# A change to a kernel

A Trainium2 kernel in Tile. Each change is traced through the code before it is run; then its result is given, and at the end why.

## The inputs

From the reference program:

~~~python
D_MODEL = 1024
BATCH = 1
SEQ = 512
DEPTH = 2
N_A_LAYERS = DEPTH // 2
N_B_LAYERS = DEPTH - N_A_LAYERS
M_EXPAND = 2
M_D_INNER = M_EXPAND * D_MODEL
M_HEADDIM = 64
M_HEADS = M_D_INNER // M_HEADDIM
M_GROUPS = 4
M_D_STATE = 128
M_D_CONV = 4
M_CHUNK = 128
M_CONV_DIM = M_D_INNER + 2 * M_GROUPS * M_D_STATE
M_IN_DIM = 2 * M_D_INNER + 2 * M_GROUPS * M_D_STATE + M_HEADS
SB_HEAD_DIM = 64
SB_HEADS = D_MODEL // SB_HEAD_DIM
SB_WIDTH = SB_HEADS * SB_HEAD_DIM
SB_BLOCK = 128
EPS = 1e-6
DEPTH_2 = 1
CHUNK = 64
PLE_DIM = 256
A_HEADS = 4
A_DK = 128
A_DV = 128
A_WIDTH = A_HEADS * A_DV
B_HEADS = 8
B_HD = 64
B_WIDTH = B_HEADS * B_HD
B_LEFT_CHUNKS = 8
B_BAND = (B_LEFT_CHUNKS + 1) * CHUNK
MAX_REL = 128
N_REL = 2 * MAX_REL + 1
D_FF = ((8 * D_MODEL // 3 + 255) // 256) * 256
IN_SIZES = (A_HEADS * A_DK, A_HEADS * A_DK, A_WIDTH, A_WIDTH,
            B_WIDTH, B_WIDTH, B_WIDTH,
            D_MODEL, D_MODEL)
D_IN = sum(IN_SIZES)
_drawn_inputs = setup_inputs
def setup_inputs(seed=0):
    out = dict(first_inputs(seed))
    for name, value in second_inputs(seed + 1).items():
        if name != "x":
            out[name + "_2"] = value
    return out
def setup_inputs(seed=0):
    import zlib
    import numpy as np
    out = dict(_drawn_inputs(seed))
    spreads = {}
    factors = {'ada_b': 4.221,
     'm_conv_b': 8.0,
     'm_d': 2.723,
     'm_norm_g': 3.727,
     'kv_ada_b': 8.0,
     'kv_norm_g': 7.299,
     'norm_mix_g_2': 7.525,
     'hgrn_onorm_g_2': 8.0,
     'attn_qnorm_g_2': 8.0,
     'attn_knorm_g_2': 8.0,
     'attn_rel_bias_2': 6.792,
     'norm_ffn_g_2': 7.11,
     'norm_ple_g_2': 64.0,
     'p_2': 3.873,
     'w_ple_gate_2': 5.779,
     'w_ple_proj_2': 3.864}
    for name, (base, spread) in spreads.items():
        noise = np.random.default_rng([zlib.crc32(name.encode()), seed]).standard_normal(out[name].shape)
        drawn = base * np.exp(spread * noise) if base else spread * noise
        out[name] = __import__('jax').numpy.asarray(drawn.astype(out[name].dtype))
    for name, factor in factors.items():
        out[name] = (out[name] * factor).astype(out[name].dtype)
    return out
~~~

## The kernel

This version passes the check below.

~~~python
from contextlib import ExitStack
import numpy as np
import concourse.bass as bass
import concourse.tile as tile
from concourse import mybir
from concourse._compat import with_exitstack
from concourse.masks import make_identity
F32 = mybir.dt.float32
F32R = mybir.dt.float32r
BF16 = mybir.dt.bfloat16
AF = mybir.ActivationFunctionType
ALU = mybir.AluOpType
AX = mybir.AxisListType
PSUM = bass.MemoryType.PSUM
DRAM = bass.MemoryType.DRAM
P = 128
T = 512
NT = T // P
D = 1024
KD = D // P
EPS = 1e-6
NEG = -1.0e30
PAR = [
    ("c", 8), ("norm_g", 16), ("ada_b", 48), ("kv_ada_b", 16), ("kv_norm_g", 8),
    ("m_conv_b", 24), ("m_conv_w", 96), ("m_norm_g", 16), ("final_g", 8),
    ("norm_mix_g_2", 8), ("hgrn_lb_logits_2", 4), ("hgrn_onorm_g_2", 1),
    ("norm_ffn_g_2", 8), ("norm_ple_g_2", 8), ("m_d", 16), ("qn", 1), ("kn", 1),
]
PCOL = {}
_c = 0
for _n, _w in PAR:
    PCOL[_n] = _c
    _c += _w
NPAR = _c
@with_exitstack
def tile_kernel(ctx: ExitStack, tc: tile.TileContext, a: dict, taps: dict = None):
    nc = tc.nc
    taps = taps or {}
    cnt = [0]
    def maker(pool):
        def mk(shape, dt=F32, tag=None, bufs=None):
            cnt[0] += 1
            kw = {} if bufs is None else {"bufs": bufs}
            return pool.tile(list(shape), dt, tag=tag, name=f"{tag}_{cnt[0]}", **kw)
        return mk
    con = maker(ctx.enter_context(tc.tile_pool(name="con", bufs=1)))
    wpl = maker(ctx.enter_context(tc.tile_pool(name="wpl", bufs=2)))
    slot = maker(ctx.enter_context(tc.tile_pool(name="slot", bufs=NSLOT)))
    sm = maker(ctx.enter_context(tc.tile_pool(name="sm", bufs=2)))
    psm = maker(ctx.enter_context(tc.tile_pool(name="psm", bufs=4, space=PSUM)))
    psx = maker(ctx.enter_context(tc.tile_pool(name="psx", bufs=4, space=PSUM)))
    phase = ExitStack()
    ypl = maker(phase.enter_context(tc.tile_pool(name="ypl", bufs=2)))
    dr = maker(ctx.enter_context(tc.tile_pool(name="dr", bufs=1, space=DRAM)))
    V, A_, G, TE = nc.vector, nc.scalar, nc.gpsimd, nc.tensor
    def S(dt=F32):
        return slot([P, T], dt, tag="s")
    def MM():
        return psm([P, T], F32, tag="mm")
    def PX():
        return psx([P, T], F32, tag="px")
    def tap(name, tiles):
        if name in taps:
            for j, t in enumerate(tiles):
                nc.sync.dma_start(taps[name][j * P:(j + 1) * P, :], t)
    ident = con([P, P], F32, "ident")
    make_identity(nc, ident)
    ones = con([P, P], F32, "ones")
    G.memset(ones, 1.0)
    mhalf = con([P, 8], F32, "mhalf")
    G.memset(mhalf, -0.5)
    up = con([P, P], F32, "up")
    G.memset(up, 1.0)
    G.affine_select(out=up, in_=up, pattern=[[1, P]], compare_op=ALU.is_ge, fill=0.0,
                    base=0, channel_multiplier=-1)
    identb = con([P, P], BF16, "identb")
    V.tensor_copy(identb, ident)
    negm = con([P, P], BF16, "negm")
    G.memset(negm, 0.0)
    G.affine_select(out=negm, in_=negm, pattern=[[-1, P]], compare_op=ALU.is_gt, fill=NEG,
                    base=0, channel_multiplier=1)
    par = con([P, NPAR], F32, "par")
    nc.sync.dma_start(par, a["par"])
    def pc(name, j=0, n=1):
        return par[:, PCOL[name] + j:PCOL[name] + j + n]
    pri, last_mm = [0], [None]
    loaded, ready = {}, {}
    def preload(name, nb, kb):
        raw = wpl([P, 1024], F32, tag="raw")
        nc.sync.dma_start(raw, a[name][nb, kb])
        loaded[name, nb, kb] = raw
    def split_panel(name, nb, kb):
        with ExitStack() as st:
            if (name, nb, kb) in ready:
                return ready[name, nb, kb]
            if pri[0]:
                st.enter_context(tc.high_priority(offset=pri[0]))
            if (name, nb, kb) not in loaded:
                preload(name, nb, kb)
            raw = loaded[name, nb, kb]
            hi = wpl([P, 1024], F32R, tag="hi")
            lo = wpl([P, 1024], F32R, tag="lo")
            A_.copy(hi, raw)
            V.tensor_tensor(lo, raw, hi.bitcast(F32), ALU.subtract)
        return hi, lo
    def mm3(out, wh, wl, xh, xl, start, stop):
        TE.matmul(out, wh, xh, start=start, stop=False)
        TE.matmul(out, wh, xl, start=False, stop=False)
        last_mm[0] = TE.matmul(out, wl, xh, start=False, stop=stop).ins
    def fm(name, blocks, xs, consume, group=1, kbs=None):
        w, kt, nw = (a[name], *PANEL.get(name, (4, 256)))
        kbs = range(w.shape[1]) if kbs is None else kbs
        blocks = list(blocks)
        sets = [blocks[:group]] + [[b] for b in blocks[group:]]
        per = nw // P
        for st in sets:
            ps = None
            for kb in kbs:
                pan = [split_panel(name, nb, kb) for nb in st]
                if ps is None:
                    ps = [[MM() for _ in range(per)] for _ in st]
                if len(st) > 1:
                    order = [(k, i, n) for k in range(kt) for i in range(len(st)) for n in range(per)]
                else:
                    order = [(k, 0, n) for n in range(per) for k in range(kt)]
                for k, i, n in order:
                    kk = (kb - kbs[0]) * kt + k
                    o = k * nw + n * P
                    hi, lo = pan[i]
                    last = kb == kbs[-1] and k == kt - 1
                    mm3(ps[i][n], hi[:, o:o + P], lo[:, o:o + P], xs[kk][0], xs[kk][1], kk == 0, last)
                    if last:
                        consume(st[i] * per + n, ps[i][n])
                        yield
    def go(*gens):
        for g in gens:
            for _ in g:
                pass
    def step(gen, n=1):
        for _ in range(n):
            next(gen, None)
    def mix(a_, b_, na, nb):
        live = [a_, b_]
        while live:
            for g, n in ((a_, na), (b_, nb)):
                if g in live:
                    for _ in range(n):
                        try:
                            next(g)
                        except StopIteration:
                            live.remove(g)
                            break
    def tm(name, nb, xs, consume):
        w = a[name]
        KB = w.shape[1]
        ps = None
        for kb in range(KB):
            hi, lo = split_panel(name, nb, kb)
            if ps is None:
                ps = [MM() for _ in range(NT)]
            for t in range(NT):
                for k in range(2):
                    kk = kb * 2 + k
                    sl = slice(t * P, (t + 1) * P)
                    wh, wl = hi[:, k * T:(k + 1) * T], lo[:, k * T:(k + 1) * T]
                    xh, xl = xs[kk]
                    TE.matmul(ps[t], xh[:, sl], wh, start=kk == 0, stop=False)
                    TE.matmul(ps[t], xh[:, sl], wl, start=False, stop=False)
                    TE.matmul(ps[t], xl[:, sl], wh, start=False, stop=kk == 2 * KB - 1)
                if kb == KB - 1:
                    consume(t, ps[t])
            yield
    def split(x):
        hi, lo = S(F32R), S(F32R)
        A_.copy(hi, x)
        V.tensor_tensor(lo, x, hi.bitcast(F32), ALU.subtract)
        return hi, lo
    def split_scaled(x, col):
        hi, lo = S(F32R), S(F32R)
        A_.activation(hi, x, AF.Copy, scale=col)
        V.scalar_tensor_tensor(lo, x, col, hi.bitcast(F32), ALU.mult, ALU.subtract)
        return hi, lo
    def rsqrt_cols(ssq, n, width, pre=None):
        v = sm([P, 64], F32, tag="st_v")[:, :width]
        if pre is None:
            V.tensor_scalar(v, ssq, 1.0 / n, EPS, ALU.mult, ALU.add)
        else:
            V.tensor_tensor(v, ssq, pre, ALU.mult)
            V.tensor_scalar(v, v, 1.0 / n, EPS, ALU.mult, ALU.add)
        r = sm([P, 64], F32, tag="st_r")[:, :width]
        t = sm([P, 64], F32, tag="st_t")[:, :width]
        if width <= 8:
            G.tensor_tensor(r, v, mhalf[:, :width], ALU.pow)
        else:
            A_.activation(t, v, AF.Sqrt)
            V.reciprocal(r, t)
        V.tensor_tensor(t, r, r, ALU.mult)
        V.scalar_tensor_tensor(t, t, -0.5, v, ALU.mult, ALU.mult)
        V.scalar_tensor_tensor(r, t, 1.5, r, ALU.add, ALU.mult)
        return r
    def col_sums(ps_cols, acc):
        for t in range(NT):
            TE.matmul(ps_cols[:, t:t + 1], acc[:, t * P:(t + 1) * P], ones[:, 0:1],
                      start=True, stop=True)
    def row_cols(ps):
        row = S()
        A_.copy(row[0:1], ps[0:1])
        ps = PX()
        for t in range(NT):
            TE.transpose(ps[:, t:t + 1], row[0:1, t * P:(t + 1) * P], ident[0:1, 0:1])
        return ps
    def rows(r):
        dg = S()
        for t in range(NT):
            V.tensor_scalar(dg[:, t * P:(t + 1) * P], ident, r[:, t:t + 1], None, ALU.mult)
        ps = PX()
        TE.matmul(ps, ones, dg, start=True, stop=True)
        return ps
    def sq_more(acc, x, scale=1.0):
        s = S()
        A_.activation(s, x, AF.Square, scale=scale)
        if acc is None:
            return s
        V.tensor_tensor(acc, acc, s, ALU.add)
        return acc
    def rms_rows(acc):
        pst = PX()
        col_sums(pst, acc)
        r = rsqrt_cols(pst[:, 0:NT], D, NT)
        return rows(r)
    def rms_sb(acc):
        ps = rms_rows(acc)
        rb = S()
        V.tensor_copy(rb, ps)
        return rb
    ct = con([P, KD], F32, "ct")
    cth = con([P, KD], F32, "cth")
    A_.activation(cth, pc("c", 0, 8), AF.Tanh, scale=0.5)
    V.tensor_scalar(cth, cth, 0.5, 0.5, ALU.mult, ALU.add)
    V.tensor_tensor(ct, cth, pc("c", 0, 8), ALU.mult)
    ada = con([P, 64], F32, "ada")
    def ada_panel(nb, kb):
        raw = wpl([P, 1024], F32, tag="araw")
        nc.sync.dma_start(raw, a["w_ada"][nb, kb])
        return raw
    def ada_bias(nb):
        j = nb * 4
        if j < 24:
            return pc("ada_b", j, 4)
        if j < 40:
            return pc("kv_ada_b", j - 24, 4)
        return pc("ada_b", 24 + j - 40, 4)
    def ada_sum(nb, ws, npe=0):
        acc = S()
        ps = PX()
        nv = KD - npe
        for kk in range(nv):
            if kk == 0:
                V.tensor_scalar(acc, ws(kk), ct[:, 0:1], None, ALU.mult)
            else:
                V.scalar_tensor_tensor(acc, ws(kk), ct[:, kk:kk + 1], acc, ALU.mult, ALU.add)
            if kk % 2 == 1:
                yield
        if npe:
            for kk in range(nv, KD):
                TE.matmul(ps[0:1], ct[:, kk:kk + 1], ws(kk), start=kk == nv, stop=False)
            TE.matmul(ps[0:1], ones[:, 0:1], acc, start=False, stop=True)
            yield
            ps = row_cols(ps)
        else:
            col_sums(ps, acc)
        V.tensor_tensor(ada[:, nb * 4:nb * 4 + 4], ps[:, 0:4], ada_bias(nb), ALU.add)
        yield
    def ada_blocks(*nbs):
        for nb in nbs:
            raws = {}
            def ws(kk):
                if kk % 2 == 0:
                    raws[0] = ada_panel(nb, kk // 2)
                return raws[0][:, kk % 2 * T:kk % 2 * T + T]
            yield from ada_sum(nb, ws)
    xT = []
    for k in range(KD):
        t = S()
        nc.sync.dma_start(t, a["xT"][k * P:(k + 1) * P, :])
        xT.append(t)
    first = {}
    for nb in range(4):
        first[nb] = []
        for kk in range(KD):
            t = S()
            nc.sync.dma_start(t, a["w_ada"][nb, kk // 2, :, kk % 2 * T:kk % 2 * T + T])
            first[nb].append(t)
        if nb == 0:
            preload("w_xbc", 2, 0)
            preload("w_xbc", 0, 0)
    NH = 32
    na = con([P, NH], F32, "na")
    G.dma_start(na, a["a_log"].to_broadcast([P, NH]))
    h = []
    g0 = con([P, KD], F32, "g0")
    with tc.manual_schedule():
        ps = PX()
        for k in range(KD):
            sq = S()
            A_.activation(sq, xT[k], AF.Square)
            TE.matmul(ps[0:1], ones[:, 0:1], sq, start=k == 0, stop=k == KD - 1)
        sums = [ada_sum(nb, lambda kk, nb=nb: first[nb][kk], 4) for nb in range(4)]
        step(sums[0], 2)
        cols = row_cols(ps)
        step(sums[0])
        rb = rows(rsqrt_cols(cols[:, 0:NT], D, NT))
        ts = [S() for _ in range(KD)]
        for nb in range(4):
            if nb < 3:
                step(sums[nb + 1], 2)
            for k in (2 * nb, 2 * nb + 1):
                V.tensor_tensor(ts[k], xT[k], rb, ALU.mult)
            go(sums[nb])
            for k in (2 * nb, 2 * nb + 1):
                V.scalar_tensor_tensor(g0[:, k:k + 1], ada[:, 2 * k:2 * k + 1], 1.0,
                                       pc("norm_g", k), ALU.add, ALU.mult)
            for k in (2 * nb, 2 * nb + 1):
                t = ts[k]
                A_.activation(t, t, AF.Identity, scale=g0[:, k:k + 1],
                              bias=ada[:, 2 * k + 1:2 * k + 2])
                h.append(split(t))
                if nb == 0:
                    key = ("w_xbc", 2 - 2 * k, 0)
                    ready[key] = split_panel(*key)
            if nb < 3:
                step(sums[nb + 1])
            if nb == 1:
                A_.activation(na, na, AF.Exp)
    def gain(name, j0, scale0, tag):
        t = con([P, KD], F32, tag)
        for i in (0, 4):
            V.scalar_tensor_tensor(t[:, i:i + 4], ada[:, scale0 + i:scale0 + i + 4], 1.0,
                                   pc(name, j0 + i, 4), ALU.add, ALU.mult)
        return t
    rbx = S()[:8]
    G.dma_start(rbx[:, 0:257], a["rel"])
    rbc = con([8, 1], F32, "rbc")
    V.tensor_copy(rbc, rbx[:, 256:257])
    V.tensor_scalar(rbx[:, 0:257], rbx[:, 0:257], rbc, None, ALU.subtract)
    V.memset(rbx[:, 257:], 0.0)
    rbd = dr([8, T], F32, tag="rbd")
    G.dma_start(rbd, rbx)
    hv = rbd.rearrange("h w -> (h w)")
    cw = con([P, 96], F32, "cw")
    V.tensor_scalar(cw, pc("m_conv_w", 0, 96), 0.5, None, ALU.mult)
    cb = con([P, 24], F32, "cb")
    V.tensor_scalar(cb, pc("m_conv_b", 0, 24), 0.5, None, ALU.mult)
    hp = con([NH, 1], F32, "hp")
    G.dma_start(hp, a["dt_bias"])
    acd = dr([NH, T], F32, tag="acd")
    acT = con([P, NT, NH], F32, "acT")
    ldT = con([P, NT, NH], F32, "ldT")
    def mamba_dt():
        dtp = MM()
        hi, lo = split_panel("w_dt", 0, 0)
        for k in range(KD):
            mm3(dtp, hi[:, k * P:(k + 1) * P], lo[:, k * P:(k + 1) * P], h[k][0], h[k][1],
                k == 0, k == KD - 1)
        zf = S()[:NH]
        V.tensor_scalar(zf, dtp[:NH], hp, None, ALU.add)
        pz = PX()
        for c in range(NT):
            TE.transpose(pz[:, c * NH:(c + 1) * NH], zf[:, c * P:(c + 1) * P], ident[:NH, :NH])
        w = [S() for _ in range(2)]
        z, u, q1, sx, s2, dt_ = [w[i // 4][:, i % 4 * P:i % 4 * P + P] for i in range(6)]
        V.tensor_copy(z, pz[:, 0:NT * NH])
        A_.activation(u, z, AF.Abs)
        A_.activation(u, u, AF.Exp, scale=-1.0)
        V.tensor_scalar(q1, u, 2.0, None, ALU.add)
        V.reciprocal(q1, q1)
        V.tensor_tensor(sx, u, q1, ALU.mult)
        V.tensor_tensor(s2, sx, sx, ALU.mult)
        V.tensor_scalar(q1, s2, 1.0 / 15, None, ALU.mult)
        for c in (13, 11, 9, 7, 5, 3):
            V.scalar_tensor_tensor(q1, q1, 1.0 / c, s2, ALU.add, ALU.mult)
        V.scalar_tensor_tensor(q1, q1, 1.0, sx, ALU.add, ALU.mult)
        V.tensor_scalar(s2, z, 0.0, None, ALU.max)
        V.scalar_tensor_tensor(dt_, q1, 2.0, s2, ALU.mult, ALU.add)
        av = u
        V.scalar_tensor_tensor(av.rearrange("p (c h) -> p c h", c=NT), dt_.rearrange("p (c h) -> p c h", c=NT),
                               -1.0, na.unsqueeze(1).to_broadcast([P, NT, NH]), ALU.mult, ALU.mult)
        pa = PX()
        for c in range(NT):
            TE.matmul(pa[:NH, c * P:(c + 1) * P], av[:, c * NH:(c + 1) * NH], up, start=True, stop=True)
        ar = S()[:NH]
        A_.copy(ar, pa[:NH])
        G.dma_start(acd, ar)
        pb = PX()
        TE.matmul(pb[:, 0:P], up, av, start=True, stop=True)
        ld = ldT.rearrange("p c h -> p (c h)")
        V.tensor_scalar(ld, dt_, 2.0 ** -60, None, ALU.max)
        A_.activation(ld, ld, AF.Ln)
        V.tensor_tensor(ld, ld, z, ALU.min)
        V.tensor_copy(acT.rearrange("p c h -> p (c h)"), pb[:, 0:P])
    def mamba_proj(g, out):
        xsT = ypl([P, NT, T], F32, tag="xsT", bufs=2)
        Y = ypl([P, 4, T], F32, tag="Y", bufs=2)
        BT = S()
        out.update(xsT=xsT, Y=Y, BT=BT)
        def conv(j, ps):
            jj = j % 6
            ch = g * 4 + jj if jj < 4 else (16 + g if jj == 4 else 20 + g)
            u, x = S(), S()
            A_.copy(x, ps)
            A_.activation(u, x, AF.Identity, bias=cb[:, ch:ch + 1], scale=cw[:, 72 + ch:73 + ch])
            for i in (1, 2, 3):
                w = cw[:, (3 - i) * 24 + ch:(3 - i) * 24 + ch + 1]
                V.scalar_tensor_tensor(u[:, i:], x[:, :T - i], w, u[:, i:], ALU.mult, ALU.add)
            th = S()
            A_.activation(th, u, AF.Tanh)
            V.scalar_tensor_tensor(u, th, 1.0, u, ALU.add, ALU.mult)
            out[jj] = u
            if jj < 4:
                A_.activation(Y[:, jj], u, AF.Copy, scale=pc("m_d", g * 4 + jj))
            if jj < 5:
                pt = PX()
                for c in range(NT):
                    TE.transpose(pt[:, c * P:(c + 1) * P], u[:, c * P:(c + 1) * P], ident)
                if jj < 4:
                    A_.copy(xsT[:, :, jj * P:(jj + 1) * P], pt.rearrange("p (c f) -> p c f", c=NT))
                else:
                    A_.copy(BT, pt)
        yield from fm("w_xbc", [g * 3 + 2, g * 3, g * 3 + 1], h, conv, group=2 if g == 0 else 1)
    def mamba_ssd(g, pj):
        xsT, Y, BT, Bf, Cf = pj["xsT"], pj["Y"], pj["BT"], pj[4], pj[5]
        state = None
        for c in range(NT):
            cs = slice(c * P, (c + 1) * P)
            gp = PX()
            TE.matmul(gp[:, 0:P], Bf[:, cs], Cf[:, cs], start=True, stop=True)
            Gm = sm([P, P], F32, tag="Gm")
            V.tensor_tensor(Gm, gp[:, 0:P], up, ALU.mult)
            if c < 3:
                xw = S()
            Es, CEs, bcs = [], [], []
            for q in range(2):
                h0 = g * 8 + q * 4
                bc = ypl([P, 4, P], F32, tag="bc", bufs=4)
                G.dma_start(bc, acd[h0:h0 + 4, cs].unsqueeze(0).to_broadcast([P, 4, P]))
                E = S().rearrange("p (h t) -> p h t", h=4)
                for hh in range(4):
                    A_.activation(E[:, hh], bc[:, hh], AF.Relu, scale=-1.0,
                                  bias=acT[:, c, h0 + hh:h0 + hh + 1])
                for hh in range(4):
                    A_.activation(E[:, hh], E[:, hh], AF.Exp, scale=-1.0,
                                  bias=ldT[:, c, h0 + hh:h0 + hh + 1])
                V.tensor_tensor(E, E, Gm.unsqueeze(1).to_broadcast([P, 4, P]), ALU.mult)
                if c < 3:
                    we = sm([P, 4], F32, tag="we")
                    V.tensor_tensor(we, bc[:, :, P - 1], acT[:, c, h0:h0 + 4], ALU.subtract)
                    V.tensor_tensor(we, we, ldT[:, c, h0:h0 + 4], ALU.add)
                    A_.activation(we, we, AF.Exp)
                    fs = slice(q * 256, (q + 1) * 256)
                    V.tensor_tensor(xw[:, fs].rearrange("p (h d) -> p h d", h=4),
                                    xsT[:, c, fs].rearrange("p (h d) -> p h d", h=4),
                                    we.unsqueeze(2).to_broadcast([P, 4, 64]), ALU.mult)
                if c > 0:
                    A_.activation(bc, bc, AF.Exp)
                    CE = S().rearrange("p (h t) -> p h t", h=4)
                    V.tensor_tensor(CE, bc, Cf[:, cs].unsqueeze(1).to_broadcast([P, 4, P]), ALU.mult)
                    CEs.append(CE)
                Es.append(E)
                bcs.append(bc)
            py = PX()
            for j in range(4):
                for e in range(2):
                    hh = 2 * j + e
                    o = py[e * 64:(e + 1) * 64, j * P:(j + 1) * P]
                    TE.matmul(o, xsT[:, c, hh * 64:(hh + 1) * 64], Es[hh // 4][:, hh % 4],
                              start=True, stop=c == 0)
                if c > 0:
                    for e in range(2):
                        hh = 2 * j + e
                        o = py[e * 64:(e + 1) * 64, j * P:(j + 1) * P]
                        TE.matmul(o, state[:, hh * 64:(hh + 1) * 64], CEs[hh // 4][:, hh % 4],
                                  start=False, stop=True)
            V.tensor_tensor(Y[:, :, cs], Y[:, :, cs], py.rearrange("p (j t) -> p j t", j=4), ALU.add)
            if c < 3:
                pst = PX()
                TE.matmul(pst, BT[:, cs], xw, start=True, stop=True)
                ns = S()
                if c == 0:
                    A_.copy(ns, pst)
                else:
                    for q in range(2):
                        fs = slice(q * 256, (q + 1) * 256)
                        V.tensor_tensor(ns[:, fs].rearrange("p (h d) -> p h d", h=4),
                                        state[:, fs].rearrange("p (h d) -> p h d", h=4),
                                        bcs[q][:, :, P - 1:P].to_broadcast([P, 4, 64]), ALU.mult)
                    V.tensor_tensor(ns, ns, pst, ALU.add)
                state = ns
            yield
    def mamba_z(g, pj):
        def zc(j, ps):
            th = S()
            A_.activation(th, ps, AF.Tanh, scale=0.5)
            V.scalar_tensor_tensor(th, th, 1.0, ps, ALU.add, ALU.mult)
            pj["z", j % 4] = th
        yield from fm("w_z", range(g * 2, g * 2 + 2), h, zc)
    def mamba_norm(g, pj):
        Y = pj["Y"]
        yt = [Y[:, j] for j in range(4)]
        for j in range(4):
            V.scalar_tensor_tensor(yt[j], yt[j], 0.5, pj["z", j], ALU.mult, ALU.mult)
        acc = None
        for y in yt:
            acc = sq_more(acc, y)
        pst = PX()
        col_sums(pst, acc)
        r = rsqrt_cols(pst[:, 0:NT], 512, NT)
        rb = rows(r)
        pj["ym"] = []
        for j in range(4):
            V.scalar_tensor_tensor(yt[j], yt[j], pc("m_norm_g", g * 4 + j), rb, ALU.mult, ALU.mult)
            pj["ym"].append(split(yt[j]))
        tap(f"yn{g}", yt)
    def mamba_out(g, pj):
        def oc(j, ps):
            V.scalar_tensor_tensor(xT[j], ps, ada[:, 16 + j:17 + j], xT[j], ALU.mult, ALU.add)
            if g == 3:
                pj["sq"] = sq_more(pj.get("sq"), xT[j])
        yield from fm("w_mout", range(4), pj["ym"], oc, kbs=[g])
    pj = [{} for _ in range(4)]
    first = mamba_proj(0, pj[0])
    step(first, 4)
    mamba_dt()
    go(first)
    pri[0] = PRI
    for g in range(3):
        ssd = mamba_ssd(g, pj[g])
        ad = ada_blocks(*((4, 5), (6, 7), (8, 9))[g])
        nxt = mamba_proj(g + 1, pj[g + 1])
        if g > 0:
            out = mamba_out(g - 1, pj[g - 1])
        zg = mamba_z(g, pj[g])
        step(ssd)
        for i in range(6):
            step(nxt)
            if i == 2:
                step(ssd)
            step(ad)
        step(ssd)
        for i in range(4):
            if g > 0:
                step(out, 2)
            step(ad)
        go(ssd)
        go(zg, ad)
        mamba_norm(g, pj[g])
    pd = dr([D, T], F32, tag="pd")
    ph = []
    for k in range(2):
        t = S()
        nc.sync.dma_start(t, a["pT"][k * P:(k + 1) * P, :])
        ph.append(split(t))
    def ple_out(j, ps):
        s = S()
        A_.copy(s, ps)
        G.dma_start(pd[j * P:(j + 1) * P, :], s)
    ple = fm("w_ple_proj", range(2), ph, ple_out)
    ssd, zg, out = mamba_ssd(3, pj[3]), mamba_z(3, pj[3]), mamba_out(2, pj[2])
    for i in range(4):
        step(ssd)
        step(zg)
    step(out, 4)
    mamba_norm(3, pj[3])
    go(out)
    step(ple, PLE1)
    go(mamba_out(3, pj[3]))
    x1 = xT
    tap("x1", x1)
    phase.close()
    vpl = maker(ctx.enter_context(tc.tile_pool(name="vpl", bufs=8, reuse_waits="tile")))
    def VS():
        return vpl([P, T], F32, tag="vs")
    zeros = vpl([P, T], F32, tag="zeros", bufs=1)
    G.memset(zeros, 0.0)
    rst = vpl([P, T], F32, tag="rst", bufs=1)
    G.memset(rst, 1.0)
    G.memset(rst.rearrange("p (c t) -> p c t", c=NT)[:, :, 0:1], 0.0)
    def spill(tiles, tag):
        d = dr([len(tiles) * P, T], F32, tag=tag)
        for j, t in enumerate(tiles):
            G.dma_start(d[j * P:(j + 1) * P, :], t)
        return d
    def unspill(d, n):
        out = []
        for j in range(n):
            t = S()
            nc.sync.dma_start(t, d[j * P:(j + 1) * P, :])
            out.append(t)
        return out
    gk = gain("kv_norm_g", 0, 32, "gk")
    rb = rms_rows(pj[3]["sq"])
    with tc.issue_after(last_mm[0]):
        go(ple)
    hk, xr = [], []
    for k in range(KD):
        x = S()
        V.tensor_tensor(x, x1[k], rb, ALU.mult)
        xr.append(x)
        t = S()
        A_.activation(t, x, AF.Identity, scale=gk[:, k:k + 1], bias=ada[:, 24 + k:25 + k])
        hk.append(split(t))
    x1d = spill(x1, "x1d")
    vt = {}
    def vproj():
        for nb in range(2):
            def vc(t, ps, nb=nb):
                vt[t, nb] = VS()
                A_.copy(vt[t, nb], ps)
            yield from tm("w_v", nb, hk, vc)
    kf, qf, sz = {}, {}, {}
    def kc(j, ps):
        kf[j] = S()
        A_.copy(kf[j], ps)
    def qc(j, ps):
        qf[j] = S()
        A_.activation(qf[j], ps, AF.Copy, scale=0.125)
    def szc(j, ps):
        s = S()
        A_.activation(s, ps, AF.Sigmoid)
        V.tensor_tensor(s, s, ps, ALU.mult)
        sz[j] = s
    osb = []
    def sb_pair(pr):
        banks = [[(0, 3, 0)], [(1, 3, 0)], [(0, 0, 0), (0, 2, P)], [(1, 0, 0), (1, 2, P)],
                 [(0, 1, 0)], [(1, 1, 0)]]
        at = {}
        for bk in banks:
            ps = PX()
            for e, i, o in bk:
                n = (i + 1) * P
                hs_ = slice(e * 64, (e + 1) * 64)
                TE.matmul(ps[:, o:o + n], qf[pr][hs_, i * P:(i + 1) * P], kf[pr][hs_, 0:n],
                          start=True, stop=False)
                TE.matmul(ps[:, o + n - P:o + n], identb, negm, start=False, stop=True)
            w = bk[-1][2] + (bk[-1][1] + 1) * P
            sg = S()
            A_.activation(sg[:, :w], ps[:, :w], AF.Sigmoid)
            r = S()
            A_.activation(r[:, :w], ps[:, :w], AF.Sigmoid, scale=-1.0)
            for e, i, o in bk:
                n = (i + 1) * P
                seg = r[:, o:o + n]
                V.tensor_tensor_scan(seg[:, ::-1], seg[:, ::-1], zeros[:, :n], 1.0, ALU.mult, ALU.add)
            V.tensor_tensor(sg[:, :w - 1], sg[:, :w - 1], r[:, 1:w], ALU.mult)
            for e, i, o in bk:
                at[e, i] = (sg, o)
        po = PX()
        aT = {}
        for grp in ([(0, 0)], [(1, 0)], [(0, 1), (0, 3)], [(1, 1), (1, 3)], [(0, 2), (1, 2)]):
            pt = PX()
            o = 0
            s = S()
            for e, j in grp:
                aT[e, j] = (s, o)
                for i in range(j, NT):
                    src, so = at[e, i]
                    TE.transpose(pt[:, o:o + P], src[:, so + j * P:so + (j + 1) * P], ident)
                    o += P
            if grp[0][1] == 0:
                V.tensor_copy(s[:, :o], pt[:, :o])
            else:
                A_.copy(s[:, :o], pt[:, :o])
        for j in range(NT):
            n = (NT - j) * P
            for e in range(2):
                s, o = aT[e, j]
                TE.matmul(po[e * 64:(e + 1) * 64, j * P:], vt[j, pr // 4][:, pr % 4 * P + e * 64:pr % 4 * P + (e + 1) * 64],
                          s[:, o:o + n], start=j == 0, stop=j == NT - 1)
        if "osb" in taps:
            t = S()
            V.tensor_copy(t, po)
            nc.sync.dma_start(taps["osb"][pr * P:(pr + 1) * P, :], t)
        V.tensor_tensor(sz[pr], sz[pr], po, ALU.mult)
        osb.append(split(sz[pr]))
    hs = []
    def sb_in():
        yield from ada_blocks(10, 11, 12, 13)
        g1 = gain("norm_g", 8, 48, "g1")
        for k in range(KD):
            V.tensor_scalar(xr[k], xr[k], g1[:, k:k + 1], ada[:, 40 + k:41 + k], ALU.mult, ALU.add)
            hs.append(split(xr[k]))
            yield
    mix(vproj(), sb_in(), 1, 2)
    go(fm("w_k", range(4), hk, kc))
    for nb in range(4):
        go(fm("w_sbin", [nb], hs, qc))
        go(fm("w_sbin", [4 + nb], hs, lambda j, ps: szc(j - 8, ps)))
        for pr in (2 * nb, 2 * nb + 1):
            sb_pair(pr)
        if nb < 2:
            go(ada_blocks(14 + nb))
    fm_g = con([P, KD], F32, "fm_g")
    V.tensor_tensor(fm_g, pc("final_g", 0, KD), pc("norm_mix_g_2", 0, KD), ALU.mult)
    x2, hm, sq = [], [], {}
    x1 = unspill(x1d, KD)
    def x2c(j, ps):
        V.scalar_tensor_tensor(x1[j], ps, ada[:, 56 + j:57 + j], x1[j], ALU.mult, ALU.add)
        x2.append(x1[j])
        hm.append(split_scaled(x1[j], fm_g[:, j:j + 1]))
        sq[1] = sq_more(sq.get(1), x1[j])
        sq[2] = sq_more(sq.get(2), x1[j], pc("final_g", j))
    go(fm("w_sbout", range(4), osb, x2c))
    tap("x2", x2)
    pst = PX()
    col_sums(pst, sq[1])
    col_sums(pst[:, NT:], sq[2])
    r1 = rsqrt_cols(pst[:, 0:NT], D, NT)
    rr = sm([P, NT], F32, tag="rr")
    V.tensor_tensor(rr, r1, r1, ALU.mult)
    r2 = rsqrt_cols(pst[:, NT:2 * NT], D, NT, pre=rr)
    r12 = con([P, NT], F32, "r12")
    V.tensor_tensor(r12, r1, r2, ALU.mult)
    ps12 = rows(r12)
    rb12 = S()
    V.tensor_copy(rb12, ps12)
    rb1 = rows(r1)
    xf = x2
    for k in range(KD):
        V.scalar_tensor_tensor(xf[k], x2[k], pc("final_g", k), rb1, ALU.mult, ALU.mult)
    tap("xf", xf)
    xfd = spill(xf, "xfd")
    lbc = con([P, 4], F32, "lbc")
    lbe = con([P, 4], F32, "lbe")
    lbr = vpl([P, 4], F32, tag="lbr", bufs=1)
    j = PCOL["hgrn_lb_logits_2"]
    G.dma_start(lbr, a["par"][:, j:j + 4])
    V.tensor_tensor(lbe, lbr, lbr, ALU.subtract)
    A_.activation(lbe, lbe, AF.Exp)
    V.reciprocal(lbc, lbe)
    V.tensor_tensor(lbe, lbe, lbc, ALU.mult)
    V.tensor_tensor(lbe, lbe, lbe, ALU.subtract)
    lba = con([P, 4], F32, "lba")
    lbo = con([P, 4], F32, "lbo")
    lbm = con([P, 4], F32, "lbm")
    lbu = con([P, 4], F32, "lbu")
    V.tensor_scalar(lbo, lbe, -1.0, 1.0, ALU.mult, ALU.add)
    V.tensor_scalar(lbm, lbe, 0.0, None, ALU.is_gt)
    V.tensor_scalar(lbu, lbm, 0.7, None, ALU.mult)
    V.tensor_scalar(lba, lbe, 2.0 ** -60, None, ALU.max)
    A_.activation(lba, lba, AF.Ln)
    V.tensor_tensor(lba, lba, lbm, ALU.mult)
    V.tensor_scalar(lbm, lbm, 1.0, 3.0e38, ALU.subtract, ALU.mult)
    V.tensor_tensor(lba, lba, lbm, ALU.add)
    lf, qa, fu, ka = {}, {}, {}, {}
    def fc(j, ps):
        x = S()
        V.tensor_tensor(x, ps, rb12, ALU.mult)
        lf[j], fu[j], ka[j] = x, S(), S()
        A_.activation(fu[j], x, AF.Sigmoid)
        A_.activation(ka[j], x, AF.Sigmoid, scale=-1.0)
        V.tensor_scalar(fu[j], fu[j], 2.0 ** -100, None, ALU.max)
        V.tensor_scalar(x, x, lba[:, j:j + 1], lbu[:, j:j + 1], ALU.max, ALU.add)
        V.tensor_scalar(ka[j], ka[j], lbo[:, j:j + 1], None, ALU.mult)
    go(fm("w_fa", range(2), hm, fc, group=2))
    def qac(j, ps):
        qa[j] = S()
        V.scalar_tensor_tensor(qa[j], ps, float(128.0 ** -0.5), rb12, ALU.mult, ALU.mult)
    go(fm("w_qa", range(2), hm, qac))
    for j in range(4):
        A_.activation(fu[j], fu[j], AF.Ln, scale=lbo[:, j:j + 1], bias=lbe[:, j:j + 1])
        V.tensor_tensor(lf[j], lf[j], fu[j], ALU.min)
    def tcopy(dst):
        def f(t, ps):
            A_.activation(dst[t], ps, AF.Copy, scale=r12[:, t:t + 1])
        return f
    it = [VS() for _ in range(NT)]
    iproj = tm("w_ia", 0, hm, tcopy(it))
    Bt = []
    for q in range(4):
        HH = S().rearrange("p (h w) -> p h w", h=2)
        G.dma_start(HH, bass.AP(hv.tensor, hv.offset + 1 + q * 2 * T, [[1, P], [T, 2], [1, 256]]))
        G.memset(HH[0:64, :, 0:64], NEG)
        Bt.append(HH)
    oraw = {}
    lm = []
    for l in range(7):
        hl = 1 << l
        m = con([P, 64], mybir.dt.int32, f"lm{l}")
        t1 = vpl([P, 64], F32, tag="lmt", bufs=2)
        G.memset(t1, 1.0)
        nb = 64 // hl
        v = t1.rearrange("p (b i) -> p b i", b=nb)
        G.affine_select(out=v, in_=v, pattern=[[-2 * hl, nb], [0, hl]], compare_op=ALU.is_ge,
                        fill=0.0, base=0, channel_multiplier=1)
        G.affine_select(out=v, in_=v, pattern=[[2 * hl, nb], [0, hl]], compare_op=ALU.is_gt,
                        fill=0.0, base=hl, channel_multiplier=-1)
        V.tensor_copy(m, t1)
        lm.append(m)
    idm = con([P, P], mybir.dt.int32, "idm")
    V.tensor_copy(idm, ident)
    def hgrn(j):
        k = ka[j]
        b = S()
        V.tensor_tensor_scan(b, rst, lf[j], 0.0, ALU.mult, ALU.add)
        q = qa[j]
        M = S()
        V.tensor_copy(M, zeros)
        pd_ = PX()
        for c in range(NT):
            cs = slice(c * P, (c + 1) * P)
            TE.matmul(pd_[:, cs], k[:, cs], q[:, cs], start=True, stop=True)
        V.copy_predicated(M.rearrange("p (c t) -> p c t", c=NT),
                          idm.unsqueeze(1).to_broadcast([P, NT, P]),
                          pd_.rearrange("p (c t) -> p c t", c=NT))
        for l in range(7):
            hl = 1 << l
            nb = T // (2 * hl)
            def vw(x):
                return x.rearrange("p (b w) -> p b w", w=2 * hl)
            W = S()
            bm = vw(b)[:, :, hl - 1:hl].to_broadcast([P, nb, hl])
            V.tensor_tensor(vw(W)[:, :, 0:hl], bm, vw(b)[:, :, 0:hl], ALU.subtract)
            V.tensor_tensor(vw(W)[:, :, hl:], vw(b)[:, :, hl:], bm, ALU.subtract)
            A_.activation(W, W, AF.Exp)
            V.tensor_tensor(vw(W)[:, :, 0:hl], vw(W)[:, :, 0:hl], vw(k)[:, :, 0:hl], ALU.mult)
            V.tensor_tensor(vw(W)[:, :, hl:], vw(W)[:, :, hl:], vw(q)[:, :, hl:], ALU.mult)
            yield
            pa = PX()
            for c in range(NT):
                cs = slice(c * P, (c + 1) * P)
                TE.matmul(pa[:, c * 64:(c + 1) * 64], W[:, cs], vw(W[:, cs])[:, :, hl:],
                          start=True, stop=True)
            V.copy_predicated(M.rearrange("p (c b w) -> p c b w", c=NT, w=2 * hl)[:, :, :, hl:],
                              lm[l].rearrange("p (b i) -> p b i", i=hl).unsqueeze(1)
                              .to_broadcast([P, NT, 64 // hl, hl]),
                              pa[:, 0:256].rearrange("p (c b i) -> p c b i", c=NT, i=hl))
            yield
        bt = b.rearrange("p (c t) -> p c t", c=NT)[:, :, P - 1:P]
        Ek = S()
        V.tensor_tensor(Ek.rearrange("p (c t) -> p c t", c=NT), bt.to_broadcast([P, NT, P]),
                        b.rearrange("p (c t) -> p c t", c=NT), ALU.subtract)
        A_.activation(Ek, Ek, AF.Exp)
        V.tensor_tensor(Ek, Ek, k, ALU.mult)
        Eq = S()
        A_.activation(Eq, b, AF.Exp)
        V.tensor_tensor(Eq, Eq, q, ALU.mult)
        eb = sm([P, NT], F32, tag="eb")
        A_.activation(eb, bt.rearrange("p c o -> p (c o)"), AF.Exp)
        pk = PX()
        for c in range(NT - 1):
            TE.transpose(pk[:, c * P:(c + 1) * P], Ek[:, c * P:(c + 1) * P], ident)
        EkT = S()
        A_.copy(EkT[:, :384], pk[:, :384])
        po = PX()
        psS = PX()
        st = None
        for c in range(NT):
            cs = slice(c * P, (c + 1) * P)
            iv = it[c][:, j * P:(j + 1) * P]
            TE.matmul(po[:, cs], iv, M[:, cs], start=True, stop=c == 0)
            if c > 0:
                TE.matmul(po[:, cs], st, Eq[:, cs], start=False, stop=True)
            if c < NT - 1:
                TE.matmul(psS[:, cs], EkT[:, cs], iv, start=True, stop=True)
                ns = sm([P, P], F32, tag="hst")
                if c == 0:
                    V.tensor_copy(ns, psS[:, cs])
                else:
                    V.scalar_tensor_tensor(ns, st, eb[:, c:c + 1], psS[:, cs], ALU.mult, ALU.add)
                st = ns
        o = S()
        A_.copy(o, po)
        oraw[j] = o
        yield
    qk = {}
    def qkc(which):
        def f(t, ps):
            x = S()
            A_.activation(x, ps, AF.Copy, scale=r12[:, t:t + 1])
            sq = S()
            A_.activation(sq, x, AF.Square)
            ss = sm([P, 8], F32, tag="ss")
            V.tensor_reduce(ss, sq.rearrange("p (h d) -> p h d", h=8), AX.X, ALU.add)
            r = rsqrt_cols(ss, 64, 8)
            V.tensor_tensor(x.rearrange("p (h d) -> p h d", h=8),
                            x.rearrange("p (h d) -> p h d", h=8),
                            r.unsqueeze(2).to_broadcast([P, 8, 64]), ALU.mult)
            qk[which, t] = x
        return f
    vbt = [VS() for _ in range(NT)]
    hgs = [hgrn(j) for j in range(4)]
    mix(iproj, hgs[0], 1, 2)
    mix(tm("w_qb", 0, hm, qkc("q")), hgs[1], 1, 2)
    mix(tm("w_kb", 0, hm, qkc("k")), hgs[2], 1, 2)
    mix(tm("w_vb", 0, hm, tcopy(vbt)), hgs[3], 1, 2)
    tap("oraw", [oraw[j] for j in range(4)])
    qn8 = con([P, 1], F32, "qn8")
    V.tensor_scalar(qn8, pc("qn"), 0.125, None, ALU.mult)
    qkf = {}
    for which in "qk":
        for j in range(4):
            pt = PX()
            for t in range(NT):
                TE.transpose(pt[:, t * P:(t + 1) * P], qk[which, t][:, j * P:(j + 1) * P], ident)
            s = S()
            A_.activation(s, pt, AF.Copy, scale=qn8 if which == "q" else pc("kn"))
            qkf[which, j] = s
    ob = []
    def band_pair(pr):
        pT = {}
        for e in range(2):
            hh = 2 * pr + e
            hs_ = slice(e * 64, (e + 1) * 64)
            for i in range(NT):
                n = (i + 1) * P
                ps = PX()
                TE.matmul(ps[:, 0:n], qkf["q", pr][hs_, i * P:(i + 1) * P], qkf["k", pr][hs_, 0:n],
                          start=True, stop=True)
                nn = min(256, n)
                V.tensor_tensor(ps[:, n - nn:n], ps[:, n - nn:n],
                                Bt[hh // 2][:, hh % 2, 0:nn][:, ::-1], ALU.add)
                mx = sm([P, 1], F32, tag="mx", bufs=4)
                V.tensor_reduce(mx, ps[:, 0:n], AX.X, ALU.max, negate=True)
                p = S()
                den = sm([P, 1], F32, tag="den", bufs=4)
                A_.activation(p[:, 0:n], ps[:, 0:n], AF.Exp, bias=mx, accum_out=den)
                V.reciprocal(den, den)
                V.tensor_scalar(p[:, 0:n], p[:, 0:n], den, None, ALU.mult)
                pT[e, i] = p
                yield
        po = PX()
        aT = {}
        for grp in ([(0, 0)], [(1, 0)], [(0, 1), (0, 3)], [(1, 1), (1, 3)], [(0, 2), (1, 2)]):
            pt = PX()
            o = 0
            s = S()
            for e, j in grp:
                aT[e, j] = (s, o)
                for i in range(j, NT):
                    TE.transpose(pt[:, o:o + P], pT[e, i][:, j * P:(j + 1) * P], ident)
                    o += P
            if grp[0][1] == 0:
                V.tensor_copy(s[:, :o], pt[:, :o])
            else:
                A_.copy(s[:, :o], pt[:, :o])
        for j in range(NT):
            n = (NT - j) * P
            for e in range(2):
                s, o = aT[e, j]
                TE.matmul(po[e * 64:(e + 1) * 64, j * P:], vbt[j][:, pr * P + e * 64:pr * P + (e + 1) * 64],
                          s[:, o:o + n], start=j == 0, stop=j == NT - 1)
        t = S()
        A_.copy(t, po)
        ob.append(split(t))
        tap(f"ob{pr}", [t])
        yield
    def band():
        for pr in range(4):
            yield from band_pair(pr)
    bnd = band()
    ga = {}
    def gac(j, ps):
        x, th = S(), S()
        V.tensor_tensor(x, ps, rb12, ALU.mult)
        A_.activation(th, x, AF.Tanh, scale=0.5)
        V.scalar_tensor_tensor(x, th, 1.0, x, ALU.add, ALU.mult)
        ga[j] = x
    oa = []
    def onorm(j):
        acc = sq_more(None, oraw[j])
        pst = PX()
        col_sums(pst, acc)
        r = rsqrt_cols(pst[:, 0:NT], 128, NT)
        V.tensor_scalar(r, r, 0.5, None, ALU.mult)
        rb = rows(r)
        V.scalar_tensor_tensor(oraw[j], oraw[j], pc("hgrn_onorm_g_2"), rb, ALU.mult, ALU.mult)
        V.tensor_tensor(oraw[j], oraw[j], ga[j], ALU.mult)
        tap(f"oa{j}", [oraw[j]])
        oa.append(split(oraw[j]))
    gates = {}
    def gtc(j, ps):
        th = S()
        V.tensor_tensor(th, ps, rb12, ALU.mult)
        A_.activation(th, th, AF.Tanh, scale=0.5)
        V.tensor_scalar(th, th, 0.5, 0.5, ALU.mult, ALU.add)
        gates[j] = th
    gg = fm("w_ga", range(2), hm, gac)
    for j in range(4):
        step(bnd, 2)
        step(gg)
        onorm(j)
    mix(fm("w_gates", range(8), hm, gtc), bnd, 2, 3)
    def bac(j, ps):
        V.tensor_tensor(gates[j], gates[j], ps, ALU.mult)
    go(fm("w_branch_a", range(4), oa, bac))
    mg = []
    def bbc(j, ps):
        V.tensor_tensor(gates[8 + j], gates[8 + j], ps, ALU.mult)
        V.tensor_tensor(gates[j], gates[j], gates[8 + j], ALU.add)
        mg.append(split(gates[j]))
    go(fm("w_branch_b", range(4), ob, bbc))
    x3 = []
    xf = unspill(xfd, KD)
    h2, h3 = [], []
    def x3c(j, ps):
        V.tensor_tensor(xf[j], ps, xf[j], ALU.add)
        x3.append(xf[j])
        sq["x3"] = sq_more(sq.get("x3"), xf[j])
        h2.append(split_scaled(xf[j], pc("norm_ffn_g_2", j)))
    go(fm("w_out", range(4), mg, x3c))
    tap("x3", x3)
    rb = rms_sb(sq["x3"])
    sg_, ff = {}, {}
    def gc(j, ps):
        x, th = S(), S()
        V.tensor_tensor(x, ps, rb, ALU.mult)
        A_.activation(th, x, AF.Tanh, scale=0.5)
        V.scalar_tensor_tensor(x, th, 1.0, x, ALU.add, ALU.mult)
        sg_[j] = x
    def uc(j, ps):
        x = S()
        V.tensor_tensor(x, ps, rb, ALU.mult)
        V.scalar_tensor_tensor(x, sg_[j], 0.5, x, ALU.mult, ALU.mult)
        ff[j] = split(x)
    def x4c(half):
        def f(j, ps):
            V.tensor_tensor(x3[j], ps, x3[j], ALU.add)
            if half:
                sq["x4"] = sq_more(sq.get("x4"), x3[j])
                h3.append(split_scaled(x3[j], pc("norm_ple_g_2", j)))
        return f
    for half in range(2):
        for nb in range(6 * half, 6 + 5 * half):
            go(fm("w_fgate", [nb], h2, gc))
            go(fm("w_fup", [nb], h2, uc))
        go(fm("w_fdown", range(2), [ff[j] for j in (range(12), range(12, 22))[half]], x4c(half),
              kbs=(range(6), range(6, 11))[half]))
    x4 = x3
    tap("x4", x4)
    rb = rms_sb(sq["x4"])
    def plec(j, ps):
        th = S()
        V.tensor_tensor(th, ps, rb, ALU.mult)
        A_.activation(th, th, AF.Tanh, scale=0.5)
        V.tensor_scalar(th, th, 0.5, 0.5, ALU.mult, ALU.add)
        pl = S()
        G.dma_start(pl, pd[j * P:(j + 1) * P, :])
        V.tensor_tensor(th, th, pl, ALU.mult)
        V.tensor_tensor(th, th, x4[j], ALU.add)
        nc.sync.dma_start(a["out"][j * P:(j + 1) * P, :], th)
    go(fm("w_pgate", range(4), h3, plec, group=2))
NSLOT = 58
PRI = 200
PLE1 = 0
PANEL = {"w_fdown": (2, 512), "w_ple_proj": (2, 512)}
def layout(I):
    def pan(w, kt, nw):
        K, N = w.shape
        w = w.reshape(K // (kt * P), kt, P, N // nw, nw)
        return np.ascontiguousarray(w.transpose(3, 0, 2, 1, 4)).reshape(N // nw, K // (kt * P), P, kt * nw)
    o = {}
    turn = np.arange(2048).reshape(2, 8, P)[::-1].transpose(1, 0, 2).reshape(-1)
    cols = {
        "c": I["c"], "norm_g": I["norm_g"],
        "ada_b": np.concatenate([I["ada_b"][0][turn], I["ada_b"][0][2048:], I["ada_b"][1]]), "kv_ada_b": I["kv_ada_b"],
        "kv_norm_g": I["kv_norm_g"], "m_conv_b": I["m_conv_b"], "m_conv_w": I["m_conv_w"],
        "m_norm_g": I["m_norm_g"], "final_g": I["final_g"], "norm_mix_g_2": I["norm_mix_g_2"],
        "hgrn_lb_logits_2": I["hgrn_lb_logits_2"], "hgrn_onorm_g_2": I["hgrn_onorm_g_2"],
        "norm_ffn_g_2": I["norm_ffn_g_2"], "norm_ple_g_2": I["norm_ple_g_2"],
        "m_d": np.repeat(I["m_d"].reshape(-1), 64),
        "qn": np.tile(I["attn_qnorm_g_2"].reshape(-1), 2),
        "kn": np.tile(I["attn_knorm_g_2"].reshape(-1), 2),
    }
    o["par"] = np.ascontiguousarray(np.concatenate([cols[n].reshape(-1, P) for n, _ in PAR]).T)
    o["dt_bias"] = np.ascontiguousarray(I["m_dt_bias"].reshape(32, 1))
    o["a_log"] = np.ascontiguousarray(I["m_a_log"].reshape(1, 32))
    o["rel"] = I["attn_rel_bias_2"][0]
    o["xT"] = np.ascontiguousarray(I["x"][0].T)
    o["pT"] = np.ascontiguousarray(I["p_2"][0, 0].T)
    o["w_ada"] = pan(np.concatenate([I["ada_w"][0][:, turn], I["ada_w"][0][:, 2048:], I["kv_ada_w"],
                                     I["ada_w"][1]], 1), 2, 512)
    mi = I["m_in_w"][0]
    o["w_z"] = pan(mi[:, :2048], 4, 256)
    order = []
    for g in range(4):
        order += list(range(2048 + g * 512, 2048 + (g + 1) * 512))
        order += list(range(4096 + g * P, 4096 + (g + 1) * P))
        order += list(range(4608 + g * P, 4608 + (g + 1) * P))
    o["w_xbc"] = pan(mi[:, order], 4, 256)
    o["w_dt"] = pan(np.concatenate([mi[:, 5120:5152], mi[:, 5024:5120]], 1), 8, 128)
    o["w_mout"] = pan(I["m_out_w"][0], 4, 256)
    o["w_k"] = pan(I["kv_w"][:, :1024], 4, 256)
    o["w_v"] = pan(I["kv_w"][:, 1024:], 2, 512)
    o["w_sbin"] = pan(I["sb_in_w"][0], 4, 256)
    o["w_sbout"] = pan(I["sb_out_w"][0], 4, 256)
    wi = I["w_in_2"][0]
    o["w_qa"] = pan(wi[:, 0:512], 4, 256)
    o["w_fa"] = pan(wi[:, 512:1024], 4, 256)
    o["w_ia"] = pan(wi[:, 1024:1536], 2, 512)
    o["w_ga"] = pan(wi[:, 1536:2048], 4, 256)
    o["w_qb"] = pan(wi[:, 2048:2560], 2, 512)
    o["w_kb"] = pan(wi[:, 2560:3072], 2, 512)
    o["w_vb"] = pan(wi[:, 3072:3584], 2, 512)
    o["w_gates"] = pan(wi[:, 3584:5632], 4, 256)
    o["w_branch_a"] = pan(I["w_branch_a_2"][0], 4, 256)
    o["w_branch_b"] = pan(I["w_branch_b_2"][0], 4, 256)
    o["w_out"] = pan(I["w_out_2"][0], 4, 256)
    o["w_fgate"] = pan(I["w_ffn_gate_2"][0], 4, 256)
    o["w_fup"] = pan(I["w_ffn_up_2"][0], 4, 256)
    o["w_fdown"] = pan(I["w_ffn_down_2"][0], 2, 512)
    o["w_pgate"] = pan(I["w_ple_gate_2"][0], 4, 256)
    o["w_ple_proj"] = pan(I["w_ple_proj_2"][0], 2, 512)
    return o
def kernel(**inputs):
    import concourse.bacc as bacc
    from concourse.bass_utils import run_bass_kernel_spmd
    arrays = layout({k: np.asarray(v) for k, v in inputs.items()})
    nc = bacc.Bacc("TRN2", target_bir_lowering=False, num_devices=1)
    aps = {k: nc.dram_tensor(k, v.shape, mybir.dt.from_np(v.dtype), kind="ExternalInput").ap()
           for k, v in arrays.items()}
    aps["out"] = nc.dram_tensor("out", (D, T), F32, kind="ExternalOutput").ap()
    with tile.TileContext(nc) as tc:
        tile_kernel(tc, aps)
    r = run_bass_kernel_spmd(nc, [arrays], core_ids=[0])
    return np.ascontiguousarray(r.results[0]["out"].T)[None]
~~~

## The check

Each version is built for the chip and then run in the instruction-level simulator with its race detector on. The run must end, and the outputs must be finite and agree with the reference within bounds. A version can fail by a data race, a semaphore race, a deadlock, NaN or inf, wrong values, a read of memory that it has not written, or a refusal by the build. The simulator fills memory that was never written with NaN and refuses most reads of bytes that still belong to an earlier tile. Tile gives a tile its slot at its first write; tiles of one tag take their slots in the order in which the code first writes them, while other ready work may be reordered; a deadlock over slots is found when the kernel is built.

## Change 1, to the kernel above

~~~diff
--- before.py
+++ after.py
@@ -419,14 +419,23 @@
             if jj < 4:
                 A_.activation(Y[:, jj], u, AF.Copy, scale=pc("m_d", g * 4 + jj))
             if jj < 5:
-                pt = PX()
-                for c in range(NT):
-                    TE.transpose(pt[:, c * P:(c + 1) * P], u[:, c * P:(c + 1) * P], ident)
-                if jj < 4:
-                    A_.copy(xsT[:, :, jj * P:(jj + 1) * P], pt.rearrange("p (c f) -> p c f", c=NT))
-                else:
-                    A_.copy(BT, pt)
-        yield from fm("w_xbc", [g * 3 + 2, g * 3, g * 3 + 1], h, conv, group=2 if g == 0 else 1)
+                late.append(lambda: turn(jj, u))
+        def turn(jj, u):
+            pt = PX()
+            for c in range(NT):
+                TE.transpose(pt[:, c * P:(c + 1) * P], u[:, c * P:(c + 1) * P], ident)
+            if jj < 4:
+                A_.copy(xsT[:, :, jj * P:(jj + 1) * P], pt.rearrange("p (c f) -> p c f", c=NT))
+            else:
+                A_.copy(BT, pt)
+        late = []
+        for _ in fm("w_xbc", [g * 3 + 2, g * 3, g * 3 + 1], h, conv, group=2 if g == 0 else 1):
+            yield
+            while len(late) > LATE:
+                late.pop(0)()
+        for f in late:
+            yield
+            f()
     def mamba_ssd(g, pj):
         xsT, Y, BT, Bf, Cf = pj["xsT"], pj["Y"], pj["BT"], pj[4], pj[5]
         state = None
@@ -550,6 +559,8 @@
             if g > 0:
                 step(out, 2)
             step(ad)
+            step(nxt, LSTEP)
+        go(nxt)
         go(ssd)
         go(zg, ad)
         mamba_norm(g, pj[g])
@@ -1049,7 +1060,9 @@
         nc.sync.dma_start(a["out"][j * P:(j + 1) * P, :], th)
     go(fm("w_pgate", range(4), h3, plec, group=2))
 NSLOT = 58
-PRI = 200
+PRI = 100
+LATE = 1
+LSTEP = 1
 PLE1 = 0
 PANEL = {"w_fdown": (2, 512), "w_ple_proj": (2, 512)}
 def layout(I):
~~~

### Trace

1. The diff, in order.
   - `conv` no longer transposes `u`. It appends `lambda: turn(jj, u)` to `late`.
   - New `turn(jj, u)` holds the old body: one `PX()` bank, four transposes, and a copy to `xsT` or `BT`.
   - `yield from fm(...)` becomes a loop that yields, pops while `len(late) > LATE`, and then drains the remainder with a yield before each call.
   - The driver gains `step(nxt, LSTEP)` in the four-trip loop, and `go(nxt)` before `go(ssd)`.
   - `PRI` goes from 200 to 100. `LATE = 1` and `LSTEP = 1` are new. No shape, tag or pool size changes.

2. Names and closures. Does the deferred lambda see a later `jj` or `u`? Both are locals of one `conv` call, and each call makes its own scope. `u` is bound once by `u, x = S(), S()` and is not rebound. The lambda therefore keeps its own pair. `late` and `turn` are locals of `mamba_proj`, bound before the `for` starts `fm`, so `conv` finds them. The `turn` array in `layout` is a local of another function. `LATE` and `LSTEP` are module globals bound before `kernel` is called. The name question closes.

3. Trips for g = 0. The blocks are [2, 0, 1] with group 2, so the first set is panels 2 and 0 and the consumed order is jj 4, 5, 0, 1, then 2, 3.
   - Step 1: jj 4, late = [4].
   - Step 2: nothing popped; jj 5 appends nothing.
   - Step 3: jj 0, late = [4, 0].
   - Step 4: pops 4 (writes `BT`), then jj 1, late = [0, 1].
   - `step(first, 4)` ends here and `mamba_dt()` runs.
   - `go(first)`: pops 0; jj 2, late [1, 2]; pops 1; jj 3, late [2, 3]; pops 2. `fm` ends, and late = [3] gets one yield and then its call.
   All five transposed blocks are emitted before `mamba_ssd(0)` starts.

4. Trips for g + 1 in the driver. Six `step(nxt)` calls consume jj 4, 5, 0, 1, 2, 3 and stop with late = [2, 3]. `turn` for 4, 0 and 1 has been emitted. Does anything leave 2 and 3 unemitted? The first `step(nxt, LSTEP)` pops 2, finishes `fm` and reaches the drain yield. The second runs turn 3 and ends. The next two hit `next(gen, None)` on a finished generator and do nothing. `go(nxt)` iterates a finished generator. So `xsT` columns 0:512 for all four chunks, and `BT`, are written in code order before the next trip's first `step(ssd)`. The same holds for pj[3], whose `nxt` is driven in trip g = 2 and whose ssd is built after the loop. No unwritten read follows.

5. Are the bytes of `u` still intact when the transpose is emitted? After `V.scalar_tensor_tensor(u, th, 1.0, u, ...)` the only later accesses to `u` are the `Y` copy, the transposes, and the ssd reads of jj 4 and 5. All are reads. The transposes are ordinary traced reads of the tile, so its release comes after them. The slot cannot be handed on early.

6. `xsT` and `Y`, two buffers each. `xsT` for g + 1 now gets its first write in turn 0, during the fourth step. It needs the slot of g − 1, whose last reader is `mamba_ssd(g - 1)`, finished by `go(ssd)` in the previous trip. `Y` is still first written in `conv`. Its predecessor two groups back ended with `mamba_norm`, also in an earlier trip. Neither tag waits on later code.

7. Can the longer life of `u` fill the 58 slots of tag "s"? Trip g = 2 at the third `step(ssd)`:
   - `xT` 8 and `h` 16 give 24.
   - pj[2] holds BT, Bf and Cf: 3. pj[3] holds the same: 3.
   - `ym` of group 1: 8.
   - Deferred u of jj 2 and 3: 2.
   - Old state 1, xw 1, E 2, CE 2, new state 1: 7.
   - ada accumulator: 1.
   The sum is 48. A `conv` trip instead of the ssd chunk has u, x, th plus at most two deferred, which is about 24 + 3 + 3 + 8 + 1 + 5 + 1 = 45. The z tiles (4) come after `out` has issued its eighth block and freed the 8 of `ym`. `mamba_norm` then needs 8 for the new `ym`, with a few transients, on 24 + 3 + 3 + 4. Below 58 everywhere in this region. In the tail after the loop the deferred tiles are gone, so its count does not grow.

8. PSUM. Does a deferred `turn` land inside an open accumulation? In the fused set of g = 0, turn 4 is emitted between consuming jj 0 and the last k matmuls of jj 1. The four `MM` tiles have four banks of pool `psm`, and `turn` writes a `psx` bank. The Trainium skill's PSUM page limits a `first_mm` clear to the bank written, so the open sums in `psm` keep their bits. For groups of one panel the order is n outer, so at a yield the other tile is either not started or finished. Each PX tile is filled and drained within `turn`. The `PX()` of `ada_sum`, as `ada_blocks` calls it, is created early but first written in `col_sums`, followed straight by its read, so it holds no bank across yields. `mamba_ssd` yields only after its banks are drained. `psx` with 4 slots cannot be blocked by a holder whose reader comes later.

9. MM slots with `mamba_dt` between steps 4 and 5. The four `MM` tiles of the fused set were all read in their own `conv` calls (`A_.copy(x, ps)` and the Identity activation), and neither `turn` nor the lambda reads `ps`. `dtp` gets a slot. In the four-trip loop, `out` holds two MM at a time. The `nxt` steps there emit no matmul of `fm`, since its last yield was reached, so no pair stacks up.

10. `PRI` 100. It enters only `tc.high_priority(offset=pri[0])` around `split_panel`. The panels of tags raw, hi and lo keep their write order, and each slot's release depends on earlier matmuls only. The smaller offset moves preference, not data or dependences. `preload` and `ready` keys are consumed before `pri[0]` is set.

11. Legality. `A_.copy` from PSUM to fp32 SBUF and the fp32 transposes against `ident` are the same instructions as before, with [128, 512] operands. No GpSimd access to PSUM is added. Values and summation order are unchanged.

12. Weighing. The riskiest new accesses are the late writes of `xsT` columns for jj 2 and 3, which ssd of the next group reads. `step(nxt, LSTEP)` followed by `go(nxt)` closes them. The slot total of 48 against 58 leaves room, and the closures bind per call. No fault was found on any schedule, and a pass is the forecast. The remaining doubt is the scheduler's reordering under the new priority.

Verdict before the run: it passes the check (chance of passing: 92 in 100).

### Result

The version passed the check.

## Why change 1 passed

A near version read memory that it had not written, or went out of bounds:

~~~text
RuntimeError: Attempt to read data for sbuf tensor xsT_191_804 (id: 165) accessed memory that's uninitialized
~~~

From that version to this one:

~~~diff
--- before.py
+++ after.py
@@ -560,4 +560,6 @@
                 step(out, 2)
             step(ad)
+            step(nxt, LSTEP)
+        go(nxt)
         go(ssd)
         go(zg, ad)
@@ -1061,4 +1063,5 @@
 PRI = 100
 LATE = 1
+LSTEP = 1
 PLE1 = 0
 PANEL = {"w_fdown": (2, 512), "w_ple_proj": (2, 512)}
~~~

The break point is the tail of each projection for g + 1. The six `step(nxt)` calls pass jj 4, 5, 0, 1, 2, 3 through `conv` and run the turns of 4, 0 and 1 only. The turns of jj 2 and 3 remain in `late`, and they are the only writers of `xsT` columns 256:512.

`step(nxt, LSTEP)` in four trips resumes the generator. The first call pops turn 2 and stops at the drain's yield, the second runs turn 3, and the rest find it finished. `go(nxt)` then guarantees the drain whatever `LSTEP` is. Both stand before the next `mamba_ssd` reads `xsT[:, c, fs]` and the 64-column heads.

The near version lacks exactly these lines. Nothing resumes `nxt` after the six steps, and the next trip binds the name anew, so two turns are never emitted. The message names an `xsT` tile as uninitialized. The reader is likely in `mamba_ssd(1, ...)`, as group 0 is drained by `go(first)`, but the message prints neither group nor instruction.

The deciding rule comes from the code: a generator emits nothing beyond its last resume. The simulator's check on unwritten memory exposed it. What the near version would give on a chip is not run.

The trace in hindsight. Step 4 decided it, with the right count of late turns and the lines that run them.

Step 6 is false in "during the fourth step": that step pops turn 4, which writes `BT`; turn 0 first writes `xsT` in the fifth.

Step 8 is false in "either not started or finished": `w_xbc` has two kb panels, so when n = 0 is consumed, n = 1 already holds 4 of its 8 k steps. Its separate `psm` bank keeps it safe.

Step 9 is false in "and the Identity activation" as a reader of the MM tile: that reads `x`; only `A_.copy(x, ps)` reads `ps`.

Step 10 is false in "each slot's release depends on earlier matmuls only": a `raw` slot is read by `A_.copy(hi, raw)` and the subtract and by no matmul, and a `hi` slot is read by the subtract as well as by matmuls. These readers also come earlier in the code than the slot's next write, so the conclusion stands.

Step 11 is false in "with [128, 512] operands" for the transposes: each takes 128 columns.

The pass settles step 12's doubt about the new priority in the simulator only.

To carry over. When work is deferred inside a generator, count the resumes its driver gives against the yields plus the drain, and find the line that exhausts it before the first reader of the deferred writes.
